# A change to a kernel

A Trainium2 kernel in raw Bass. Each change is traced through the code before it is run; then its result is given, and at the end why.

## The inputs

From the reference program:

~~~python
D_MODEL = 1024
BATCH = 1
SEQ = 512
DEPTH = 1
N_META = 16
ATT_HEADS = 8
ATT_HEAD_DIM = D_MODEL // 16
ATT_WIDTH = ATT_HEADS * ATT_HEAD_DIM
KV_LATENT = D_MODEL // 8
IDX_HEADS = 4
IDX_DIM = D_MODEL // 16
TOPK_MAX = 256
Q_BLOCK = 128
ML_HEADS = 4
ML_V_DIM = D_MODEL // 8
ML_QK_DIM = ML_V_DIM // 2
ML_WIDTH = ML_HEADS * ML_V_DIM
ML_CHUNK = 64
CONV_WIDTH = 4
GATE_SOFTCAP = 15.0
M_INIT = -1e30
D_FF = ((8 * D_MODEL // 3 + 255) // 256) * 256
LN_EPS = 1e-5
IN_SIZES = (ATT_WIDTH, KV_LATENT, IDX_HEADS * IDX_DIM, IDX_DIM, IDX_HEADS,
            2 * ML_HEADS * ML_QK_DIM, ML_WIDTH, ML_WIDTH, ML_HEADS, ML_HEADS)
D_IN = sum(IN_SIZES)
kernel_name = "hymba_dsa_mlstm_macaron_deepnorm"
_drawn_inputs = setup_inputs
def setup_inputs(seed: int = 0) -> dict:
    key = jax.random.key(seed)
    ks = jax.random.split(key, 24)
    beta = (8 * DEPTH) ** -0.25
    f32 = jnp.float32
    def nrm(k, shape, scale):
        return jax.random.normal(k, shape, f32) * scale
    return {
        "x": nrm(ks[0], (BATCH, SEQ, D_MODEL), 1.0),
        "meta_tokens": nrm(ks[1], (N_META, D_MODEL), 1.0),
        "ln1_g": 1.0 + nrm(ks[2], (DEPTH, D_MODEL), 0.02),
        "ln1_b": nrm(ks[3], (DEPTH, D_MODEL), 0.02),
        "ffn1_w_gate": nrm(ks[4], (DEPTH, D_MODEL, D_FF), D_MODEL ** -0.5),
        "ffn1_w_up": nrm(ks[5], (DEPTH, D_MODEL, D_FF), D_MODEL ** -0.5),
        "ffn1_w_down": nrm(ks[6], (DEPTH, D_FF, D_MODEL), D_FF ** -0.5 * beta),
        "w_in": nrm(ks[7], (DEPTH, D_MODEL, D_IN), D_MODEL ** -0.5),
        "w_uk": nrm(ks[8], (DEPTH, ATT_HEADS, ATT_HEAD_DIM, KV_LATENT), ATT_HEAD_DIM ** -0.5),
        "w_uv": nrm(ks[9], (DEPTH, ATT_HEADS, KV_LATENT, ATT_HEAD_DIM), KV_LATENT ** -0.5),
        "kv_norm_g": 1.0 + nrm(ks[10], (DEPTH, KV_LATENT), 0.02),
        "conv_w": nrm(ks[11], (DEPTH, CONV_WIDTH, 2 * ML_HEADS * ML_QK_DIM), CONV_WIDTH ** -0.5),
        "b_igate": nrm(ks[12], (DEPTH, ML_HEADS), 0.1),
        "b_fgate": jnp.linspace(3.0, 6.0, ML_HEADS, dtype=f32)[None, :] + nrm(ks[13], (DEPTH, ML_HEADS), 0.1),
        "ml_norm_g": 1.0 + nrm(ks[14], (DEPTH, ML_WIDTH), 0.02),
        "w_out": nrm(ks[15], (DEPTH, D_MODEL, D_MODEL), D_MODEL ** -0.5 * beta),
        "ln2_g": 1.0 + nrm(ks[16], (DEPTH, D_MODEL), 0.02),
        "ln2_b": nrm(ks[17], (DEPTH, D_MODEL), 0.02),
        "ffn2_w_gate": nrm(ks[18], (DEPTH, D_MODEL, D_FF), D_MODEL ** -0.5),
        "ffn2_w_up": nrm(ks[19], (DEPTH, D_MODEL, D_FF), D_MODEL ** -0.5),
        "ffn2_w_down": nrm(ks[20], (DEPTH, D_FF, D_MODEL), D_FF ** -0.5 * beta),
        "ln3_g": 1.0 + nrm(ks[21], (DEPTH, D_MODEL), 0.02),
        "ln3_b": nrm(ks[22], (DEPTH, D_MODEL), 0.02),
    }
def setup_inputs(seed=0):
    import zlib
    import numpy as np
    out = dict(_drawn_inputs(seed))
    spreads = {}
    factors = {'kv_norm_g': 8.0,
     'b_igate': 64.0,
     'ml_norm_g': 44.838,
     'ln2_g': 2.832,
     'ln2_b': 2.835,
     'ln3_g': 7.568,
     'ln3_b': 7.78}
    for name, (base, spread) in spreads.items():
        noise = np.random.default_rng([zlib.crc32(name.encode()), seed]).standard_normal(out[name].shape)
        drawn = base * np.exp(spread * noise) if base else spread * noise
        out[name] = __import__('jax').numpy.asarray(drawn.astype(out[name].dtype))
    for name, factor in factors.items():
        out[name] = (out[name] * factor).astype(out[name].dtype)
    return out
~~~

## The kernel

This version passes the check below. Parts that the changes do not touch are left out, as marked.

~~~python
from contextlib import ExitStack
import numpy as np
import concourse.bass as bass
from concourse import mybir
F32 = mybir.dt.float32
F32R = mybir.dt.float32r
ALU = mybir.AluOpType
ACT = mybir.ActivationFunctionType
AX = mybir.AxisListType
P = 128
D = 1024
KT = D // P
N_META = 16
SEQ = 512
T = N_META + SEQ
HT = T // 2
D_FF = 2816
FT = D_FF // P
ATT_H, ATT_D, LAT = 8, 64, 128
IDX_H = 4
TOPK = min(256, SEQ // 4)
ML_H, ML_DV = 4, 128
CONV = 4
SOFTCAP = 15.0
EPS = 1e-5
ALPHA = 2.0 ** 0.25
IDX_SCALE = IDX_H ** -0.5 * 64 ** -0.5
ATT_SCALE = ATT_D ** -0.5
K_SCALE = 64 ** -0.5
START = [0] + [N_META + P * j for j in range(4)]
ROWS = [N_META] + [P] * 4
NT = len(START)
END = [s + r for s, r in zip(START, ROWS)]
C_QA, C_CKV, C_QI, C_KI, C_WI = 0, 512, 640, 896, 960
C_QK, C_V, C_O, C_IF = 964, 1476, 1988, 2500
S_KI, S_WI, S_IF = 128, 192, 248
UW = 2048
HALF_W = UW // 2
HALF_FT = FT // 2
HALF_SEQ = SEQ // 2
DOWN_W = HALF_FT * P
FFN_UNITS = FT + 2 * KT
MIX_UNITS = 14
UNIT0 = {0: 0, 2: FFN_UNITS + MIX_UNITS}
MIX0 = FFN_UNITS
# ... lines 46 to 51 stand in the diff
V_MLG, V_CONV = 32, 36
NV = V_CONV + CONV * 4
WARM_START, WARM_NORM = 10, 32
MASKED, TAKEN, UNPICKED = -2.0e38, -3.0e38, -1.0e30
ABSENT = 3.2e38
DROPS = END[1] - TOPK
def build(nc, a, out):
    ctx = ExitStack()
    with ctx:
        def sb(name, shape, dt=F32, scope=ctx):
            return scope.enter_context(nc.sbuf_tensor(name, shape, dt))
        def sem(name):
            return ctx.enter_context(nc.semaphore(name))
        ps = ctx.enter_context(nc.psum_tensor("ps", [P, 8, 512], F32))
        def pair(b):
            return ps[:, b:b + 2, 0:HT]
        x = sb("x", [P, KT, T])
        wraw = sb("wraw", [P, 2, UW])
        whi = sb("whi", [P, 2, UW], F32R)
        wlo = sb("wlo", [P, 2, UW], F32R)
        sil = sb("sil", [P, 2, T])
        ht = sb("ht", [P, 2, T])
        ident = sb("ident", [P, P])
        mean_w = sb("mean_w", [P, P])
        vec = sb("vec", [P, NV])
        vrows = sb("vrows", [NV, P])
        zsum, ssum = ht[:, 0, :], ht[:, 1, :]
        def cols(v, p):
            return halves(v) if p == 0 else v[:, N_META:T]
        def flat(v, p):
            return v if p == 0 else v[:, N_META:T]
        def bank(b, p):
            return pair(b) if p == 0 else ps[:, b, :]
        def moving(v, p):
            if p == 0:
                return [(e, HT, v[:, e * HT:(e + 1) * HT]) for e in range(2)]
            return [(0, SEQ, v[:, N_META:T])]
        def halves(v):
            return v.rearrange("p (b n) -> p b n", b=2)
        split_scope = ExitStack()
        xh = sb("xh", [P, KT, T], F32R, split_scope)
        xl = sb("xl", [P, KT, T], F32R, split_scope)
        with ExitStack() as s:
            xin = sb("xin", [P, NT, D], F32, s)
        with ExitStack() as s:
            hh = sb("hh", [P, FT, T], F32R, s)
            hl = sb("hl", [P, FT, T], F32R, s)
        with ExitStack() as s:
            qi = sb("qi", [P, 4, T], F32, s)
            qa = sb("qa", [P, 4, T], F32, s)
            ql = sb("ql", [P, ATT_H, T], F32, s)
            ct = sb("ct", [P, T], F32, s)
            cs = sb("cs", [P, NT, 256], F32, s)
            wuk = sb("wuk", [P, 4, LAT], F32, s)
            wuv = sb("wuv", [P, ATT_H, ATT_D], F32, s)
            qk = sb("qk", [P, 4, T], F32, s)
            upad = sb("upad", [P, 4 * (T + CONV - 1)], F32, s)
            v1 = sb("v1", [P, NT, ML_H, VW], F32, s)
            sg = sb("sg", [P, 4, T], F32, s)
            sc = sb("sc", [P, sum(END[1:])], F32, s)
            rows = sb("rows", [P, 2, T], F32, s)
            kvg = sb("kvg", [P, LAT], F32, s)
            bg = sb("bg", [P, 8], F32, s)
            wi = sb("wi", [P, NT, IDX_H], F32, s)
            gate = sb("gate", [P, NT, 8], F32, s)
            gate2 = sb("gate2", [P, NT, 4], F32, s)
            tok = sb("tok", [P, NT, 12], F32, s)
            top8 = sb("top8", [P, 2, 8], F32, s)
            keep8 = sb("keep8", [P, 2, 8], F32, s)
            crms = sb("crms", [P, 2, NT], F32, s)
            smax = sb("smax", [P, NT, ATT_H], F32, s)
            nmax = sb("nmax", [P, NT, ATT_H], F32, s)
            rsum = sb("rsum", [P, NT, ATT_H], F32, s)
            rinv = sb("rinv", [P, NT, ATT_H], F32, s)
            bst = sb("bst", [P, ML_H * 4, 6], F32, s)
            mv = sb("mv", [P, ML_H * 4, 2], F32, s)
            mls = sb("mls", [P, 3, ML_H * 4], F32, s)
        split_scope.close()
        with ExitStack() as s:
            zrow = sb("zrow", [P, 4, D], F32, s)
            gb = sb("gb", [P, 2, D], F32, s)
        bst3 = sil[:, 0, 0:4 * KT * 6].rearrange("p (j n) -> p j n", j=4)
        mv3 = sil[:, 0, 192:200].rearrange("p (j n) -> p j n", j=4)
        sd3, rstd3 = sil[:, 0, 200:204], sil[:, 0, 204:208]
        SC_OFF = [None] + [sum(END[1:j]) for j in range(1, NT)]
        kit = qi[:, 2, :]
# ... lines 138 to 144 stand in the diff
        qs = wt_flat[:, 6 * P + 2 * SEQ:6 * P + 4 * SEQ].rearrange("p (c q) -> p c q", c=2)
        st = wt_flat[:, 6 * P + 4 * SEQ:6 * P + 4 * SEQ + 8 * VW].rearrange("p (j c v) -> p j c v", j=4, c=2)
        qi_flat = qi[:, :, :].rearrange("p c t -> p (c t)")
        wts = qi_flat[:, 0:4 * SEQ].rearrange("p (j g q) -> p j g q", j=4, g=ML_H)
        place = (0, 2, 1, 3)
        kw = sil[:, :, :].rearrange("p e t -> p (e t)")[:, 0:1024].rearrange("p (i f) -> p i f", i=4)
        e_arg, k_arg = sil[0:4, 0, :], sil[0:4, 1, :]
        up = upad[:, :].rearrange("p (c t) -> p c t", c=4)
        nums = upad[:, 0:ML_H * 4 * VW].rearrange("p (h j v) -> p h j v", h=ML_H, j=4)
        pbuf = [qi[:, :, :], upad[:, 0:4 * T].rearrange("p (h t) -> p h t", h=4)]
        pt_flat = v1[:, :, :, :].rearrange("p j h v -> p (j h v)")
        qk_flat = qk[:, :, :].rearrange("p c t -> p (c t)")
        olt = [qk_flat[:, g * 512:(g + 1) * 512] for g in range(2)]
        yatt = qk_flat[:, 1024:1536]
        ig_row, lf_row = ht[0:4, 0, :], ht[0:4, 1, :]
        def yml(h):
            return (ht if h < 2 else rows)[:, h % 2, N_META:T]
        b_row, m_row = rows[0:4, 0, :], rows[0:4, 1, :]
        cmat = cs[:, :, 0:LAT]
        x_split = sem("x_split")
        const_ready = sem("const_ready")
        rows_in = [sem(f"rows_in{c}") for c in range(2)]
        vrows_in = sem("vrows_in")
        x_turned = sem("x_turned")
        vec_turned = sem("vec_turned")
        vec_ready = sem("vec_ready")
        x_copied = sem("x_copied")
        xin_hi = sem("xin_hi")
        raw_in = [sem("raw_in0"), sem("raw_in1")]
        gate0_in = sem("gate0_in")
        gate0_hi = sem("gate0_hi")
        gate0_lo = sem("gate0_lo")
        w_hi = sem("w_hi")
        w_lo = sem("w_lo")
        w_used = sem("w_used")
        F = []
        for p in range(3):
            names = ["gate_done", "silu_done", "mul_done", "hh_done", "hl_done"] if p != 1 else []
            names += ["z_done"]
            if p != 2:
                names += ["sq_done", "sums_done", "zsum_done", "stats_done", "mu2_done", "var_done", "varc_done",
                          "sd_done", "rstd_done", "sub_done", "norm_done", "hi_done", "aff_done", "split_done"]
            F.append({n: sem(f"{n}{p}") for n in names})
        half_done = sem("half_done")
        proj_evac = sem("proj_evac")
# ... lines 190 to 238 left out
        yml_lo = sem("yml_lo")
        ql_done = sem("ql_done")
        ql_ready = sem("ql_ready")
        s_done = sem("s_done")
        s_masked = sem("s_masked")
        nmax_ready = sem("nmax_ready")
        p_ready = sem("p_ready")
# ... lines 246 to 248 left out
        pv_step = sem("pv_step")
        ol_ready = sem("ol_ready")
        y_done = sem("y_done")
        y_ready = sem("y_ready")
        yt_turned = sem("yt_turned")
        ya_hi = sem("ya_hi")
        ya_lo = sem("ya_lo")
# ... lines 256 to 267 left out
        def landed(u, s, late):
            return 16 * u + (32 - 16 * s + (16 if late and s else 0))
# ... lines 270 to 283 left out
        def _(sp):
            w_in = kview(a["w_in"])
            w_out = kview(a["w_out"])
            def load_inputs(c):
                w = slice(c * (D // 2), (c + 1) * (D // 2))
                sp.dma_start(xin[0:N_META, 0, w], a["meta_tokens"][:, w]).then_inc(rows_in[c], 16)
                sp.dma_start(xin[:, 1:NT, w], a["x"][0].rearrange("(j p) d -> p j d", p=P)[:, :, w]).then_inc(rows_in[c], 16)
# ... lines 291 to 332 left out
            def mixer():
                for n in range(MIX_UNITS):
# ... lines 335 to 345 left out
                    if n < N_PROJ:
# ... lines 347 to 349 left out
                    else:
                        src = w_out[:, :, (n - N_PROJ) * 256:(n - N_PROJ + 1) * 256]
# ... lines 352 to 376 left out
        def _(pool):
# ... lines 378 to 391 left out
            def sums(p):
# ... lines 393 to 395 left out
                else:
                    pool.wait_ge(nm_spread, ML_H)
                    pool.wait_ge(tok_turned, 1)
                    pool.wait_ge(yml_lo, ML_H)
# ... lines 400 to 426 left out
            def mixer():
# ... lines 428 to 447 left out
                for j in range(1, NT):
# ... lines 449 to 474 left out
                mix_lo(N_PROJ)
                causal_mask(NT - 1)
                for h in range(ML_H):
                    pool.wait_ge(yml_hi, h + 1)
                    pool.tensor_tensor(xl[:, 4 + h, N_META:T], yml(h), xh[:, 4 + h, N_META:T].bitcast(F32),
                                       ALU.subtract)\
                        .then_inc(yml_lo, 1)
                mix_lo(N_PROJ + 1)
# ... lines 483 to 490 left out
        def _(act):
# ... lines 492 to 496 left out
            def hi(u, s, width, late, first=False):
                act.wait_ge(raw_in[s], landed(u, s, late))
# ... lines 499 to 513 left out
            def ffn(p):
                s, u0, late = F[p], UNIT0[p], p > 0
# ... lines 516 to 523 left out
                hi(u0 + 2, 0, UW, late)
                hidden(1, 1, True)
                with act.Fori(1, FT // 2 - 1) as i:
                    for e in range(2):
                        hi(2 * i + (u0 + 1 + e), 1 - e, UW, late)
                        hidden(2 * i + e, e, False)
                hi(u0 + FT - 1, 1, UW, late)
                hidden(FT - 2, 0, False)
                hi(u0 + FT, 0, DOWN_W, late)
                hidden(FT - 1, 1, False)
                hi(u0 + FT + 1, 1, DOWN_W, late)
                hi(u0 + FT + 2, 0, DOWN_W, late)
                with act.Fori(0, KT // 2 - 1) as i:
                    for e in range(2):
# ... lines 538 to 540 left out
                        hi(2 * m + (u0 + FT + 3), 1, DOWN_W, late)
                        hi(2 * m + (u0 + FT + 4), 0, DOWN_W, late)
# ... lines 543 to 546 left out
                hi(u0 + FT + 15, 1, DOWN_W, late)
                if p == 0:
                    hi(MIX0, 0, UW, late)
# ... lines 550 to 585 left out
            def mixer():
# ... lines 587 to 603 left out
                for k in range(4 * (NT - 1)):
# ... lines 605 to 642 left out
                def decays(h):
                    act.wait_ge(nm_spread, h + 1)
                    for j in range(1, NT):
# ... lines 646 to 653 left out
                                       ACT.Copy).then_inc(num_copied, 1)
                qk_out(4)
                act.wait_ge(tok_turned, 1)
                tt = ps[:, 6, 0:NT * 12].rearrange("p (j e) -> p j e", e=12)
                act.activation(tok[:, :, 0:4], tt[:, :, 0:4], ACT.Copy, scale=-1.0).then_inc(tok_ready, 1)
                act.activation(tok[:, :, 4:12], tt[:, :, 4:12], ACT.Exp).then_inc(tok_ready, 1)
                act.wait_ge(tok_ready, 2)
                for c, b in ((0, 4), (1, 7)):
                    act.wait_ge(esp_spread, c + 1)
                    act.activation(esp[:, c, :], ps[:, b, :], ACT.Exp).then_inc(esp_ready, 1)
                qk_out(5)
                decays(0)
                for c in range(4):
                    silu_qk(c)
                decays(1)
                v_out(6, 0)
                v_out(6, 1)
                decays(2)
                decays(3)
                v_out(7, 0)
                v_out(7, 1)
                o_out(16)
                o_out(17)
                hi(MIX0 + 10, 0, UW, True)
                copy_num(1)
                copy_num(2)
                o_out(18)
                copy_num(3)
                copy_num(4)
                o_out(19)
                mlstm_sd()
                for h in range(ATT_H):
                    act.wait_ge(ql_done, h + 1)
                    act.activation(ql[:, h, N_META:T], ps[:, 4 + h % 4, :], ACT.Copy).then_inc(ql_ready, 1)
                attention()
                for m in range(KT):
                    square(1, m, m % 2)
                    if m in LATE_UNITS:
                        hi(MIX0 + LATE_UNITS[m], LATE_UNITS[m] % 2, UW, True)
                hi(UNIT0[2] + 1, 1, UW, True)
            def mlstm_sd():
                act.wait_ge(ml_var, 1)
                act.activation(mls[:, 0, :], mls[:, 0, :], ACT.Sqrt).then_inc(ml_sd, 1)
            def mlstm_hi(h):
                act.wait_ge(yml_ready, h + 1)
# ... lines 699 to 705 stand in the diff
                        h = 4 * g + q
                        act.wait_ge(nmax_ready, k + 1)
                        if q == 0 and G >= 2:
                            act.wait_ge(pt_turned, TP0[G - 1])
                        if q == 0 and G == 1:
                            act.wait_ge(hn_turned, ML_H)
                        act.activation(pbuf[G % 2][:, q, 0:n], sil[:, k % 2, 0:n], ACT.Exp,
                                       bias=nmax[:, j, h:h + 1], scale=ATT_SCALE,
                                       accum_out=rsum[:, j, h:h + 1]).then_inc(p_ready, 1)
                def copy_odd(G, tiles):
                    for i in tiles:
                        t = TP0[G] + i
                        if t % 2 == 1:
                            act.wait_ge(pt_turned, t + 1)
                            if t >= 2:
                                act.wait_ge(pv_step, t - 1)
                            act.activation(pt_flat[0:ROWS[i], 512:1024], ps[0:ROWS[i], 1, :], ACT.Copy)\
                                .then_inc(pt_odd, 1)
                late = None
                for G in range(GROUPS + 1):
                    for half in range(2):
                        if G < GROUPS:
                            exps(G, (2 * half, 2 * half + 1))
                        if half == 0:
                            if G >= 1:
                                copy_odd(G - 1, (0, 1))
                        if (G, half) in ((0, 1), (1, 0)):
                            for h in (2 * G, 2 * G + 1):
                                mlstm_hi(h)
# ... lines 735 to 754 stand in the diff
            ffn(0)
            norm(0)
            mixer()
            norm(1)
            ffn(2)
            last_rows(0)
            last_rows(1)
        @block.tensor
        def _(pe):
            def split_product(s, col, k, b, first, last, data, p=0, passes=(0, 1, 2)):
                w_h, w_l = whi[:, s, col:col + P], wlo[:, s, col:col + P]
                a_h, a_l = data
                for n, (w, v) in enumerate(((w_h, a_h), (w_l, a_h), (w_h, a_l))):
                    if n in passes:
                        for e, width, mov in moving(v[:, k, :], p):
                            mm = pe.matmul(ps[:, b + e, 0:width], w, mov, start=(first and n == 0), stop=(last and n == 2))
                return mm
            X = (xh, xl)
            def turn(k):
                b = 4 + 2 * (k % 2)
                if k >= 2:
                    pe.wait_ge(x_copied, k - 1)
                if k % 4 == 0:
                    pe.wait_ge(rows_in[k // 4], 16 * 2)
                for j in range(NT):
                    dst = ps[:, b, START[j]:END[j]] if j < 4 else ps[:, b + 1, 0:P]
                    tp = pe.transpose(dst, xin[0:ROWS[j], j, k * P:(k + 1) * P], ident[0:ROWS[j], 0:ROWS[j]])
                tp.then_inc(x_turned, 1)
            def ffn(p):
                s, u0 = F[p], UNIT0[p]
                x_hi, x_ready = (xin_hi, x_split) if p == 0 else (F[1]["hi_done"], F[1]["split_done"])
                def first_unit(ks, ms):
                    for k in ks:
                        for passes, done in (((0, 1), x_hi), ((2,), x_ready)):
                            pe.wait_ge(done, k + 1)
                            for m in ms:
                                mm = split_product(0, m * KT * P + k * P, k, 2 * m, k == 0, k == KT - 1, X, p, passes)
                                if k == KT - 1 and passes == (2,):
                                    mm.then_inc(w_used if m else s["gate_done"], 1)
                if p == 0:
                    pe.wait_ge(const_ready, 2)
                    keep_warm(WARM_START)
                    for k in range(4):
                        turn(k)
                    pe.wait_ge(gate0_lo, 1)
# ... lines 800 to 924 left out
            def unit_v(n):
# ... lines 926 to 928 left out
                for j in range(NT):
# ... lines 930 to 935 left out
            def mixer():
# ... lines 937 to 952 left out
                for c in range(2):
                    for j in range(NT):
# ... lines 955 to 963 left out
                for k in range(4 * (NT - 1)):
# ... lines 965 to 981 left out
                pe.wait_ge(relu_done, 4 * (NT - 1))
                pe.wait_ge(c_ready, 1)
                for j in range(NT):
# ... lines 985 to 988 left out
                def turn_rows(src, b):
                    for j in range(NT):
# ... lines 991 to 1000 left out
                for j in range(NT):
# ... lines 1002 to 1034 left out
                for n in range(N_PROJ, MIX_UNITS):
                    for c in range(2):
                        if (n, c) > (N_PROJ + 1, 0):
                            out_product(n, c, MLSTM_K, True)
                        if (n, c) == (N_PROJ, 0):
                            pe.wait_ge(ya_lo, NT - 1)
                        out_product(n, c, ATT_K, False)
            MLSTM_K, ATT_K = (4, 5, 6, 7), (0, 1, 2, 3)
            def out_product(n, c, ks, first):
                m = 2 * (n - N_PROJ) + c
                s = (MIX0 + n) % 2
                if first:
                    pe.wait_ge(w_lo, MIX0 + n + 1)
                    if m >= 4:
                        pe.wait_ge(F[1]["z_done"], m - 3)
                for k in ks:
                    mm = split_product(s, k * 256 + c * P, k, 4 + m % 4, first and k == ks[0], not first and k == ks[-1], X, 1)
                if not first:
                    mm.then_inc(w_used if c else half_done, 1)
# ... lines 1054 to 1078 left out
            def state_steps():
                pe.wait_ge(kw_ready, 4)
                pe.wait_ge(proj_evac, 16)
                for i in range(4):
                    for h in range(ML_H):
# ... lines 1084 to 1086 left out
                                       v1[0:ROWS[i], i, h, :], start=True, stop=True)
                    mm.then_inc(inc_done, 1)
            def scores(j):
                if j == 1:
                    pe.wait_ge(arg_done, 16)
                else:
                    pe.wait_ge(wt_ready, j - 1)
                for h in range(ML_H):
                    r0 = 64 * (h % 2)
                    mm = pe.matmul(ps[:, 5 + h % 2, (h // 2) * P:(h // 2 + 1) * P], qk[r0:r0 + 64, 2 + h // 2, START[j]:END[j]],
                                   qk[r0:r0 + 64, h // 2, START[j]:END[j]], start=True, stop=True)
                mm.then_inc(s_turned, 1)
            def numerators(j):
                pe.wait_ge(wt_ready, j)
                if j == 1:
                    pe.wait_ge(st_ready, 1)
                    pe.wait_ge(qs_ready, 2)
                for p in range(2):
                    for h in (2 * p, 2 * p + 1):
                        if j > 1 and p == 0:
                            pe.wait_ge(num_copied, 2 * (j - 1) - 1 + h)
                        pe.matmul(ps[:, 4 + 3 * (h % 2), p * VW:(p + 1) * VW], wts[:, j - 1, place[h], :], v1[:, j, h, :],
                                  start=True, stop=False)
                    for h in (2 * p, 2 * p + 1):
                        r0 = 64 * (h % 2)
                        mm = pe.matmul(ps[:, 4 + 3 * (h % 2), p * VW:(p + 1) * VW], qs[r0:r0 + 64, p, (j - 1) * P:j * P],
                                       st[r0:r0 + 64, j - 1, p, :], start=False, stop=True)
                        if p == 1:
                            mm.then_inc(num_done, 1)
            def lat_queries():
                pe.wait_ge(wt_ready, 4)
                pe.wait_ge(par_in, 16 * 5)
                for h in range(ATT_H):
                    r0 = 64 * (h % 2)
                    if h in (0, 3):
                        pe.wait_ge(num_copied, 8 - (h == 0))
                    if h >= 4:
                        pe.wait_ge(ql_ready, h - 3)
                    pe.matmul(ps[:, 4 + h % 4, :], wuk[r0:r0 + 64, h // 2, :], qa[r0:r0 + 64, h // 2, N_META:T],
                              start=True, stop=True).then_inc(ql_done, 1)
            def turn_mlstm(heads):
                pe.wait_ge(proj_evac, 2 * N_PROJ)
                for h in heads:
                    pe.wait_ge(hn_ready, h + 1)
                    for j in range(4):
                        mm = pe.transpose(ps[:, h, j * P:(j + 1) * P], nums[:, h, j, 0:ML_DV], ident[:, :])
# ... lines 1133 to 1142 stand in the diff
                    w = n // parts
                    for e in range(parts):
                        mm = pe.matmul(ps[:, 4 + 2 * (k % 2) + e, 0:w], ql[:, h, START[j]:END[j]],
                                       ct[:, e * w:(e + 1) * w], start=True, stop=True)
                    mm.then_inc(s_done, 1)
                def turn(G, i):
                    t = TP0[G] + i
                    if i == 0:
                        pe.wait_ge(p_ready, 4 * G + 4)
                    if t >= 2:
                        pe.wait_ge(pt_even if t % 2 == 0 else pt_odd, t // 2)
                    for q in range(4):
                        mm = pe.transpose(ps[0:ROWS[i], t % 2, q * P:(q + 1) * P], pbuf[G % 2][:, q, START[i]:END[i]],
                                          ident[:, :])
                    mm.then_inc(pt_turned, 1)
                def weigh(G, i):
                    t = TP0[G] + i
                    pe.wait_ge(pt_even if t % 2 == 0 else pt_odd, t // 2 + 1)
# ... lines 1161 to 1183 stand in the diff
                                scores(4 * G + q)
                        if G == 0:
                            turn_mlstm((2 * half, 2 * half + 1))
                        if half == 0:
                            if G == 1:
                                pe.wait_ge(yml_ready, 2)
                            if late is not None:
                                project(late)
                            if G >= 1:
                                turn(G - 1, 0)
                                turn(G - 1, 1)
                    if G >= 1:
                        if G == 1:
                            pe.wait_ge(yml_ready, ML_H)
                        for i in range(last_tile + 1):
                            if 2 <= i + 1 <= last_tile:
                                turn(G - 1, i + 1)
# ... lines 1201 to 1210 stand in the diff
                out_product(N_PROJ + 1, 0, MLSTM_K, True)
            ffn(0)
            stats(0)
            keep_warm(WARM_NORM)
            mixer()
            stats(1)
            keep_warm(WARM_NORM)
            ffn(2)
        @block.vector
        def _(dve):
            n_dv = [0]
            def link(ins):
                n_dv[0] += 1
                ins.then_inc(dv, 1)
                dve.wait_ge(dv, n_dv[0])
            def lo(u, s, width):
                dve.wait_ge(w_hi, u + 1)
                dve.tensor_tensor(wlo[:, s, 0:width], wraw[:, s, 0:width], whi[:, s, 0:width].bitcast(F32), ALU.subtract)\
                    .then_inc(w_lo, 1)
            def inputs():
                for k in range(KT):
                    b = 4 + 2 * (k % 2)
                    if k in (3, 4):
                        w = slice(0, HALF_W) if k == 3 else slice(HALF_W, UW)
                        dve.wait_ge(gate0_hi if k == 3 else w_hi, 1)
                        dve.tensor_tensor(wlo[:, 0, w], wraw[:, 0, w], whi[:, 0, w].bitcast(F32), ALU.subtract)\
                            .then_inc(gate0_lo if k == 3 else w_lo, 1)
                    dve.wait_ge(x_turned, k + 1)
                    dve.tensor_copy(x[:, k, 0:END[3]], ps[:, b, 0:END[3]])
                    dve.tensor_copy(x[:, k, END[3]:T], ps[:, b + 1, 0:P]).then_inc(x_copied, 1)
            def residual(p, m, b, c):
                if p == 1:
                    filled(dve, 2 * N_PROJ + m)
                else:
                    dve.wait_ge(w_used, 2 * m + (UNIT0[p] + FT + 2))
                z = cols(x[:, m, :], p)
                if p == 2 and not (isinstance(m, int) and m < 2):
                    dve.wait_ge(z_turned, m - 1)
                dve.scalar_tensor_tensor(ht[:, b // 2, N_META:T] if p == 2 else z, bank(b, p), c, z, ALU.mult, ALU.add)\
                    .then_inc(F[p]["z_done"], 1)
            def ffn(p):
                s, u0 = F[p], UNIT0[p]
                def hidden(f, e):
                    dve.wait_ge(w_used, f + (u0 + 1))
                    dve.wait_ge(s["silu_done"], f + 1)
# ... lines 1256 to 1382 left out
            def index_scores():
# ... lines 1384 to 1386 left out
                dve.tensor_tensor(gate[:, :, :], cs[:, :, S_IF:S_IF + 8], bg[:, :].unsqueeze(1).broadcast_to([P, NT, 8]), ALU.add)\
                    .then_inc(gate_in, 1)
                sq = qk_flat[:, 0:NT * LAT].rearrange("p (j c) -> p j c", j=NT)
# ... lines 1390 to 1395 left out
                link(dve.tensor_tensor(cmat, cmat, crms[:, 0, :].unsqueeze(2).broadcast_to([P, NT, LAT]), ALU.mult))
                dve.tensor_tensor(cmat, cmat, kvg[:, :].unsqueeze(1).broadcast_to([P, NT, LAT]), ALU.mult).then_inc(c_ready, 1)
                for k in range(4 * (NT - 1)):
# ... lines 1399 to 1426 left out
            def gate_rows():
# ... lines 1428 to 1441 left out
                for j in range(1, NT):
                    dve.tensor_scalar(e_arg[:, START[j]:END[j]], lf_row[:, START[j]:END[j]], m_row[:, START[j] - 1:START[j]],
                                      None, ALU.add)
                for j in range(NT):
# ... lines 1446 to 1466 left out
            def decayed_keys():
                for i in range(4):
# ... lines 1469 to 1471 left out
                    dve.scalar_tensor_tensor(kw[0:R, i, :].rearrange("p (h d) -> p h d", h=ML_H),
                                             kt.rearrange("p (h d) -> p h d", h=ML_H), K_SCALE,
                                             tok[0:R, i, 8:12].unsqueeze(2).broadcast_to([R, ML_H, 64]),
# ... lines 1475 to 1488 left out
            def mlstm():
                def weights(j):
                    dve.wait_ge(s_turned, j)
                    if j == 1:
                        dve.wait_ge(wt_masked, ML_H)
                    d = wts[:, j - 1, :, :].rearrange("p (b c) q -> p b (c q)", b=2)
                    dve.scalar_tensor_tensor(d, ps[:, 5:7, 0:2 * P], K_SCALE, d, ALU.mult, ALU.mult).then_inc(wt_ready, 1)
                for j, r0, r1 in ((1, 5, 7), (2, 7, 10), (3, 10, 13), (4, 13, TOPK // 8)):
                    weights(j)
                    select(4, r0, r1)
                mlstm_norm()
            def mlstm_norm():
                for j in range(4):
                    dve.wait_ge(num_copied, 2 * (j + 1))
                    for h in range(ML_H):
                        dve.bn_stats(bst[:, h * 4 + j, :], nums[:, h, j, 0:ML_DV]).then_inc(dv, 1)
                        n_dv[0] += 1
                dve.wait_ge(dv, n_dv[0])
                for q in range(ML_H * 4):
                    dve.bn_aggr(mv[:, q, :], bst[:, q, :]).then_inc(dv, 1)
                    n_dv[0] += 1
                dve.wait_ge(dv, n_dv[0])
                hj = lambda v: v.rearrange("p (h j) -> p h j", h=ML_H)
                em = tok[:, :, :].rearrange("p j e -> p e j")[:, 4:8, 1:NT]
                den = nums[:, :, :, ML_DV]
                link(dve.scalar_tensor_tensor(hj(mls[:, 0, :]), den, -1.0, den, ALU.mult, ALU.max))
                link(dve.tensor_tensor(hj(mls[:, 0, :]), hj(mls[:, 0, :]), em, ALU.max))
                link(dve.reciprocal(mls[:, 1, :], mls[:, 0, :]))
                link(dve.tensor_tensor(mls[:, 0, :], mls[:, 1, :], mls[:, 1, :], ALU.mult))
                link(dve.tensor_tensor(mls[:, 0, :], mls[:, 0, :], mv[:, :, 1], ALU.mult))
                dve.tensor_scalar(mls[:, 0, :], mls[:, 0, :], EPS, None, ALU.add).then_inc(ml_var, 1)
                dve.wait_ge(ml_sd, 1)
                link(dve.reciprocal(mls[:, 2, :], mls[:, 0, :]))
                link(dve.tensor_tensor(mls[:, 2, :], mls[:, 2, :], mls[:, 1, :], ALU.mult))
            def normed_mlstm(heads):
                for h in heads:
                    for j in range(4):
                        q = h * 4 + j
                        v = nums[:, h, j, 0:ML_DV]
                        ins = dve.tensor_scalar(v, v, mv[:, q, 0:1], mls[:, 2, q:q + 1], ALU.subtract, ALU.mult)
                    ins.then_inc(hn_ready, 1)
            def gated_mlstm(heads):
                for h in heads:
                    dve.wait_ge(hn_turned, h + 1)
                    g = vec[:, V_MLG + h:V_MLG + h + 1]
                    dve.scalar_tensor_tensor(yml(h), ps[:, h, :], g, sg[:, h, N_META:T], ALU.mult, ALU.mult)\
# ... lines 1535 to 1541 stand in the diff
                        dve.wait_ge(p_ready, k - 1)
                    if h == 0:
                        dve.wait_ge(mask_ready, j)
                    dst, msk = (like_keys(v, n) for v in (sil[:, k % 2, 0:n], sc[:, SC_OFF[j]:SC_OFF[j] + n]))
                    dve.tensor_tensor_reduce(dst, keys(P, n, 4 + 2 * (k % 2)), msk, 1.0, -3.0e38, ALU.add, ALU.max,
                                             smax[:, j, h:h + 1]).then_inc(s_masked, 1)
# ... lines 1548 to 1564 stand in the diff
                late = None
                def copy_even(G, tiles):
                    for i in tiles:
                        t = TP0[G] + i
                        if t % 2 == 0:
                            dve.wait_ge(pt_turned, t + 1)
                            if t >= 2:
# ... lines 1572 to 1578 stand in the diff
                                masked(4 * G + q)
                        if (G, half) == (0, 0):
                            normed_mlstm((2, 3))
                        if (G, half) in ((0, 1), (1, 0)):
                            gated_mlstm((2 * G, 2 * G + 1))
                        if half == 0:
                            if late is not None:
                                normalise(late)
                            if G >= 1:
                                copy_even(G - 1, (0, 1))
                    if G >= 1:
# ... lines 1590 to 1596 stand in the diff
            ffn(0)
            norm(0)
            lo(MIX0 + 1, 1, UW)
            index_scores()
            drop_lowest()
            gate_rows()
            lo(MIX0 + 5, 1, UW)
            select(2)
            convolve((0, 1))
            select(3, 0, 6)
            convolve((2, 3))
            decayed_queries()
            select(3, 6)
            decayed_keys()
            select(4, 0, 5)
            states()
            mlstm()
            attention()
            for m in range(KT):
                residual(1, m, 4 + m % 4, 1.0 / ALPHA)
                if m in LATE_UNITS:
                    lo(MIX0 + LATE_UNITS[m], LATE_UNITS[m] % 2, UW)
            norm(1)
            lo(UNIT0[2] + 1, 1, UW)
            ffn(2)
            norm_rows()
_INS = ["x", "meta_tokens", "ln1_g", "ln1_b", "ffn1_w_gate", "ffn1_w_up", "ffn1_w_down", "w_in", "w_uk", "w_uv",
        "kv_norm_g", "conv_w", "b_igate", "b_fgate", "ml_norm_g", "w_out", "ln2_g", "ln2_b",
        "ffn2_w_gate", "ffn2_w_up", "ffn2_w_down", "ln3_g", "ln3_b"]
def kernel(**inputs):
    import concourse.bacc as _bacc
    from concourse.bass_utils import run_bass_kernel_spmd as _run
    nc = _bacc.Bacc("TRN2", target_bir_lowering=False, num_devices=1)
    arrays, aps = {}, {}
    for name in _INS:
        v = np.ascontiguousarray(inputs[name])
        arrays[f"in_{name}"] = v
        aps[name] = nc.dram_tensor(f"in_{name}", v.shape, mybir.dt.from_np(v.dtype), kind="ExternalInput").ap()
    out = nc.dram_tensor("out_0", (1, SEQ, D), F32, kind="ExternalOutput").ap()
    build(nc, aps, out)
    r = _run(nc, [arrays], core_ids=[0])
    return r.results[0]["out_0"]
~~~

## The check

Each version is built for the chip and then run in the instruction-level simulator with its race detector on. The run must end, and the outputs must be finite and agree with the reference within bounds. A version can fail by a data race, a semaphore race, a deadlock, NaN or inf, wrong values, a read of memory that it has not written, or a refusal by the build. The simulator fills memory that was never written with NaN and refuses most reads of bytes that still belong to an earlier tile.

## Change 1, to the kernel above

~~~diff
--- before.py
+++ after.py
@@ -46,6 +46,7 @@
 N_PROJ = 10
 LATE_UNITS = {1: 12, 3: 13, 5: 14}
 GROUPS = 2 * (NT - 1)
+ATT_ORDER = (4, 3, 2, 1)
 VW = ML_DV + 2
 V_G = [0, 16]
 V_B = [8, 24]
@@ -138,7 +139,7 @@
         wt_flat = ql[:, :, :].rearrange("p h t -> p (h t)")
         TP0 = [0]
         for G in range(GROUPS):
-            TP0.append(TP0[-1] + G // 2 + 2)
+            TP0.append(TP0[-1] + ATT_ORDER[G // 2] + 1)
         sel = wt_flat[:, 0:4 * P]
         selp = wt_flat[:, 4 * P:6 * P]
         esp = wt_flat[:, 6 * P:6 * P + 2 * SEQ].rearrange("p (c q) -> p c q", c=2)
@@ -699,7 +700,7 @@
                 act.activation(xh[:, 4 + h, N_META:T], yml(h), ACT.Copy).then_inc(yml_hi, 1)
             def attention():
                 def exps(G, qs):
-                    j, g = 1 + G // 2, G % 2
+                    j, g = ATT_ORDER[G // 2], G % 2
                     n = END[j]
                     for q in qs:
                         k = 4 * G + q
@@ -735,20 +736,21 @@
                         if (G, half) == (2, 1):
                             hi(MIX0 + 11, 1, UW, True)
                     if G >= 1:
-                        j, g = 1 + (G - 1) // 2, (G - 1) % 2
-                        copy_odd(G - 1, range(2, j + 1))
+                        n, g = 1 + (G - 1) // 2, (G - 1) % 2
+                        copy_odd(G - 1, range(2, ATT_ORDER[n - 1] + 1))
                         act.wait_ge(pv_step, TP0[G])
                         if G - 1 >= 2:
-                            act.wait_ge(y_done, j - 1)
+                            act.wait_ge(y_done, n - 1)
                         act.activation(olt[g], ps[:, 3, :], ACT.Copy).then_inc(ol_ready, 1)
                         if late is not None:
                             att_hi(late)
                             late = None
                         if g == 1:
-                            late = j
+                            late = n
                 att_hi(NT - 1)
-            def att_hi(j):
-                act.wait_ge(yt_turned, j)
+            def att_hi(n):
+                j = ATT_ORDER[n - 1]
+                act.wait_ge(yt_turned, n)
                 act.activation(xh[:, 0:4, START[j]:END[j]], ps[:, 2, :].rearrange("p (c r) -> p c r", c=4),
                                ACT.Copy).then_inc(ya_hi, 1)
             input_hi()
@@ -1133,10 +1135,10 @@
                     mm.then_inc(hn_turned, 1)
             def attention():
                 def scores(k):
-                    j, h = 1 + k // ATT_H, k % ATT_H
+                    j, h = ATT_ORDER[k // ATT_H], k % ATT_H
                     n = END[j]
                     if k < 3:
-                        pe.wait_ge(ql_ready, (5, 7, ATT_H)[k])
+                        pe.wait_ge(ql_ready, (6, ATT_H, ATT_H)[k])
                     if k >= 2:
                         pe.wait_ge(s_masked, k - 1)
                     parts = 1 if n <= 512 else 2
@@ -1161,23 +1163,27 @@
                     if i == 0 and G >= 1:
                         pe.wait_ge(ol_ready, G)
                     pe.matmul(ps[:, 3, :], cmat[0:ROWS[i], i, :], pt_flat[0:ROWS[i], (t % 2) * 512:(t % 2 + 1) * 512],
-                              start=(i == 0), stop=(i == 1 + G // 2)).then_inc(pv_step, 1)
-                def project(j):
-                    pe.wait_ge(ol_ready, 2 * j)
-                    if j >= 2:
-                        pe.wait_ge(ya_lo, j - 1)
+                              start=(i == 0), stop=(i == ATT_ORDER[G // 2])).then_inc(pv_step, 1)
+                def project(n):
+                    pe.wait_ge(ol_ready, 2 * n)
+                    if n >= 2:
+                        pe.wait_ge(ya_lo, n - 1)
                     for h in range(ATT_H):
                         mm = pe.matmul(ps[:, 2, h * ATT_D:(h + 1) * ATT_D], olt[h // 4][:, (h % 4) * P:(h % 4 + 1) * P],
                                        wuv[:, h, :], start=True, stop=True)
                     mm.then_inc(y_done, 1)
-                def turn_y(j):
-                    pe.wait_ge(y_ready, j)
+                def turn_y(n):
+                    pe.wait_ge(y_ready, n)
                     for c in range(4):
                         mm = pe.transpose(ps[:, 2, c * P:(c + 1) * P], yatt[:, c * P:(c + 1) * P], ident[:, :])
                     mm.then_inc(yt_turned, 1)
                 late = None
                 for G in range(GROUPS + 1):
-                    last_tile = 1 + (G - 1) // 2
+                    last_tile = ATT_ORDER[(G - 1) // 2]
+                    if G == GROUPS:
+                        pe.wait_ge(yml_lo, ML_H)
+                        pe.wait_ge(s_masked, ATT_H * (NT - 1))
+                        out_product(N_PROJ, 0, MLSTM_K, True)
                     for half in range(2):
                         if G < GROUPS:
                             for q in (2 * half, 2 * half + 1):
@@ -1201,10 +1207,7 @@
                             weigh(G - 1, i)
                         if late is not None:
                             turn_y(late)
-                        late = last_tile if (G - 1) % 2 else None
-                pe.wait_ge(yml_lo, ML_H)
-                pe.wait_ge(s_masked, ATT_H * (NT - 1))
-                out_product(N_PROJ, 0, MLSTM_K, True)
+                        late = 1 + (G - 1) // 2 if (G - 1) % 2 else None
                 project(late)
                 out_product(N_PROJ, 1, MLSTM_K, True)
                 turn_y(late)
@@ -1535,7 +1538,7 @@
                         .then_inc(yml_ready, 1)
             def attention():
                 def masked(k):
-                    j, h = 1 + k // ATT_H, k % ATT_H
+                    j, h = ATT_ORDER[k // ATT_H], k % ATT_H
                     n = END[j]
                     dve.wait_ge(s_done, k + 1)
                     if k >= 2:
@@ -1548,17 +1551,19 @@
                     dve.wait_ge(s_masked, k + 1)
                     dve.tensor_scalar(nmax[:, j, h:h + 1], smax[:, j, h:h + 1], -ATT_SCALE, None, ALU.mult)\
                         .then_inc(nmax_ready, 1)
-                def normalise(j):
-                    dve.wait_ge(p_ready, ATT_H * j)
+                def normalise(n):
+                    j = ATT_ORDER[n - 1]
+                    dve.wait_ge(p_ready, ATT_H * n)
                     link(dve.reciprocal(rinv[:, j, :], rsum[:, j, :]))
-                    dve.wait_ge(y_done, j)
-                    if j >= 2:
-                        dve.wait_ge(yt_turned, j - 1)
+                    dve.wait_ge(y_done, n)
+                    if n >= 2:
+                        dve.wait_ge(yt_turned, n - 1)
                     dve.tensor_tensor(yatt.rearrange("p (h d) -> p h d", h=ATT_H),
                                       ps[:, 2, :].rearrange("p (h d) -> p h d", h=ATT_H),
                                       rinv[:, j, :].unsqueeze(2).broadcast_to([P, ATT_H, ATT_D]), ALU.mult).then_inc(y_ready, 1)
-                def att_lo(j):
-                    dve.wait_ge(ya_hi, j)
+                def att_lo(n):
+                    j = ATT_ORDER[n - 1]
+                    dve.wait_ge(ya_hi, n)
                     dve.tensor_tensor(xl[:, 0:4, START[j]:END[j]], ps[:, 2, :].rearrange("p (c r) -> p c r", c=4),
                                       xh[:, 0:4, START[j]:END[j]].bitcast(F32), ALU.subtract).then_inc(ya_lo, 1)
                 normed_mlstm((0, 1))
@@ -1572,7 +1577,7 @@
                                 dve.wait_ge(pv_step, t - 1)
                             dve.tensor_copy(pt_flat[0:ROWS[i], 0:512], ps[0:ROWS[i], 0, :]).then_inc(pt_even, 1)
                 for G in range(GROUPS + 1):
-                    last_tile = 1 + (G - 1) // 2
+                    last_tile = ATT_ORDER[(G - 1) // 2]
                     for half in range(2):
                         if G < GROUPS:
                             for q in (2 * half, 2 * half + 1):
@@ -1590,7 +1595,7 @@
                         copy_even(G - 1, range(2, last_tile + 1))
                         if late is not None:
                             att_lo(late)
-                        late = last_tile if (G - 1) % 2 else None
+                        late = 1 + (G - 1) // 2 if (G - 1) % 2 else None
                 normalise(late)
                 att_lo(late)
             inputs()
~~~

### Trace

1. The hunks in order.
- New constant `ATT_ORDER = (4, 3, 2, 1)`. `TP0` steps by `ATT_ORDER[G // 2] + 1`.
- ACT: `exps` takes j from the order. The loop counts n for `y_done`, and `att_hi(n)` maps n to j for the `xh` columns.
- PE: `scores` takes j from the order, and its `ql_ready` waits become 6, 8, 8. The `stop` of `weigh` follows the order. `project` and `turn_y` count n.
- PE: `out_product(N_PROJ, 0, MLSTM_K, True)` and its two waits move from after the loop to the start of G == 8.
- DVE: `masked`, `normalise`, `att_lo`, `last_tile` and `late` are remapped in the same way.

2. `TP0` runs 0, 5, 10, 14, 18, 21, 24, 26, 28; the old values were 0, 2, 4, 7, 10, 14, 18, 23, 28. `weigh` stops at i = 4, 4, 3, 3, 2, 2, 1, 1, so each group has one start and one stop. Do the parity waits survive the new starting parities? `turn` waits for `t // 2` copies of its parity. For t = 5 that is two odd copies, of tiles 1 and 3, and for t = 10 it is five even copies. `weigh` waits for `t // 2 + 1`, its own copy. The copies wait `pv_step >= t - 1`, which frees the slot last used by t - 2. These counts depend only on t.

3. Turn and copy progress, group 0 (tiles 0 to 4), handled at G = 1. PE turns 0 and 1, then weighs 0. It then turns 2 (needs copy 0) and weighs 1, turns 3 (needs copy 1) and weighs 2, turns 4 and weighs 3, and weighs 4. DVE copies 0, 2, 4; ACT copies 1, 3. Copy 2 waits `pv_step` 1, which weigh 0 gives. Copy 3 waits 2 and copy 4 waits 3. Middle: group 3 has t = 14 to 17; its first copy waits `pv_step` 13, all from group 2. Last: group 7 has t = 26, 27, and `range(2, 2)` is empty on both copying engines. There is no cycle.

4. PSUM for the first wide scores. At k = 0, n = END[4] = 528, so parts = 2, w = 264 and banks 4 and 5 are written. Is bank 5 still being read as a latent query? `ps[:, 4 + h % 4, :]` puts h = 5 in bank 5, and `ql_ready` 6 follows the ACT read of it. At k = 1, banks 6 and 7 held h = 6 and 7, and the wait of 8 covers both. At k = 2, `s_masked` 1 frees banks 4 and 5. Earlier numerators in 4 and 7 are behind `num_copied` 7 and 8, and the mLSTM scores in 5 and 6 are behind `wt_ready` 4. The old values (5, 7) would have left banks 5 and 7 open; the diff changes them.

5. `ct` is now read over all 528 columns at k = 0. Its writing lines are left out. The copies of `ct` come from PSUM, so the Trainium skill's PSUM page leaves only VectorE or ScalarE as reader. Both supply later increments that PE takes before scores, `wt_ready` 4 from DVE and `ql_ready` from ACT, and both queues are described there as strict FIFO. The exact wait is unseen, and the printed lines show no late writer.

6. The mask. `masked(0)` waits `mask_ready` 4 at once. Can pool reach it without attention progress? Pool runs `mix_lo(N_PROJ)` then `causal_mask(NT - 1)`, both before its first `yml_hi` wait. ACT issues `hi(MIX0 + 10, 0, UW, True)` before `copy_num(1)`, ahead of attention. DVE ends `select(4, 13, TOPK // 8)` before `mlstm_norm()`. The bodies of the pool helpers are left out, but their printed prerequisites precede attention. Later waits for 3, 2 and 1 hold already. Masks for j = 1 to 3 stay in disjoint `SC_OFF` ranges of `sc`, and no printed line overwrites them during attention.

7. Wider first writes. `sil[:, k % 2, 0:528]` now covers all of `kw` and the tail of `k_arg`. `states()` comes earlier on DVE and PE's key products signal `inc_done`; the body of `states()` is left out. The tail `sil[0:4, 1, 496:528]` was read for `tok`, which `kw` itself needed.
`pbuf[0]` is `qi`, overlapping `wts`. The first exp follows `nmax_ready` 1, hence `s_done` 1, hence every numerator matmul; TensorE matmuls complete in program order.
`pbuf[1]` overlaps `nums` (2080 of the 2112 columns). ACT waits `hn_turned` 4 before its first write there, after the last transpose of `nums`. `den` was read in a linked DVE op before `hn_ready`.

8. `pbuf` reuse: G = 2 waits `pt_turned` TP0[1] = 5, group 0 complete; G = 7 waits TP0[6] = 24, groups 0 to 5, including group 5, the previous user of the same half. `sil` reuse: `masked(k)` waits `p_ready` k - 1, which is exp k - 2. Columns beyond END[j] left from wider tiles are not read, since `turn` stops at the tile count.

9. Ordinals. `project(1)` is at G = 3 and waits `ol_ready` 2; at G = 3 ACT has n = 2 and waits `y_done` 1 before refilling `olt[0]`. `project(2)` waits `ya_lo` 1, freeing bank 2. `normalise(1)` waits `p_ready` 8 and uses `rsum[:, 4]`, written by exps 0 to 7. `att_hi(1)` and `att_lo(1)` both write columns of j = 4; n = 4 writes j = 1 in the final calls. All three engines end with 4, and the four column ranges cover N_META:T before `ya_lo` 4 admits `ATT_K`. At G = 0, index -1 gives last_tile 1, unused there.

10. The moved product. It writes bank 4 (m = 0) and reads `xh` and `xl` k = 4 to 7. Does its wait for `s_masked` 32 stall? PE has issued all scores in G = 7; DVE's masks there need `p_ready` up to 30, and ACT's exps need only `pt_turned` 24. `yml_lo` 4 follows from `mlstm_hi` at (0,1) and (1,0). `w_lo` 49 comes from the pool's `mix_lo(N_PROJ)`, ahead of that. None needs a G = 8 action by PE. The group stays open in bank 4 while G = 8 starts groups in banks 0, 1 and 3. The Trainium skill's PSUM page confines a first-matmul clear to its own 2 KiB bank, so the partial sum survives until `ATT_K`.

11. Names: ACT's outer `n` does not reach `exps`, which sets its own n, and `copy_odd` takes its tiles as an argument. Shapes at 528 columns already occurred for j = 4, so `keys` and `like_keys` meet no new shape.

12. No fault stands. The riskiest new access is the two-bank score write at k = 0 and 1, closed by `pe.wait_ge(ql_ready, (6, ATT_H, ATT_H)[k])`; next is the early full-mask wait, where the helper bodies are unseen. The forecast is a pass.

Verdict before the run: it passes the check (chance of passing: 90 in 100).

### Result

The version passed the check. It also gave the right result on a Trainium2 chip.

## Why change 1 passed

A near version failed with a data race:

~~~text
PsumBankConflict: PSUM bank conflict (core 0): PE WRITE(ps) and the earlier Activation READ(ps) both use PSUM bank 5, partitions 0-31, and nothing orders them: the earlier instruction is Activation instruction #217 and engine PE is only synchronized with Activation instructions through #216.
Prior Instruction I-950 : ACT Activation wait:S[ql_done]>=6 out=[dt.float32@ql_set+2656:[[4224, 128], [1, 512]]] in=[dt.float32@ps_set+2560:[[4096, 128], [1, 512]], 0, 1, 0] func=ActivationFunctionType.Copy  update:S[ql_ready]++1
[cut]
~~~

From that version to this one:

~~~diff
--- before.py
+++ after.py
@@ -1139,5 +1139,5 @@
                     n = END[j]
                     if k < 3:
-                        pe.wait_ge(ql_ready, (5, 7, ATT_H)[k])
+                        pe.wait_ge(ql_ready, (6, ATT_H, ATT_H)[k])
                     if k >= 2:
                         pe.wait_ge(s_masked, k - 1)
~~~

The riskiest place is the first score products. `ATT_ORDER` makes k = 0 use j = 4, so n = END[4] = 528, `parts` is 2 and w = 264. The products of k = 0 therefore write banks 4 and 5, and those of k = 1 write banks 6 and 7. `lat_queries` had just filled `ps[:, 4 + h % 4, :]`, and ACT was copying those banks into `ql`.

Head 5 sits in bank 5, and its copy is the sixth `ql_ready`. Heads 6 and 7 sit in banks 6 and 7, and the eighth increment covers both. `(6, ATT_H, ATT_H)[k]` waits for exactly these.

The near version kept `(5, 7, ATT_H)`. Its message names the ACT copy that waits `ql_done` >= 6 and reads ps+2560, which is 5 x 512, so head 5 in bank 5. PE was synchronized only through #216, the instruction before it. By the same count, bank 7 at k = 1 was also open (not run separately).

In the original kernel j = 1 came first, with n = 144 and one part. Its k = 0 and k = 1 wrote only banks 4 and 6, which 5 and 7 cover.

The deciding rule is that two engines' accesses to one bank and quadrant must be ordered. The PSUM page of the Trainium skill and the message agree on it.

The trace in hindsight. Step 4 decided it: it found the two-bank write and named banks 5 and 7 as open under the old counts, which the near run confirms for bank 5.

Step 10 has one false phrase: "ACT's exps need only `pt_turned` 24". Each exp also has `act.wait_ge(nmax_ready, k + 1)`, up to 32 in G = 7. DVE supplies that after the mask, so there is still no cycle. Step 3 also misstates one count: of the 13 `pv_step` increments that the first copy of group 3 waits for, ten come from groups 0 and 1 and only three from group 2. All come from earlier groups, so its conclusion stands.

Step 5 on the writer of `ct`, step 6 on the pool helpers and step 7 on `states()` rested partly on left-out lines. The simulator pass answers these doubts for the checker. The chip gave the right result, though one right result does not by itself prove an order.

To carry over. When a change reorders tiles of different widths, recompute how many PSUM banks the first iterations now write, and check that each start-up wait count covers the last reader of every one of those banks.
